# A change to a kernel

A Trainium2 kernel in raw Bass. Each change is traced through the code before it is run; then its result is given, and at the end why.

## The inputs

From the reference program:

~~~python
D_MODEL = 1024
BATCH = 1
SEQ = 256
DEPTH = 1
CHUNK = 64
N_MIXERS = 3
PLE_DIM = 256
D_FF = 4 * D_MODEL
NORM_EPS = 1e-6
SSM_GROUP = 16
SSM_GROUPS = D_MODEL // SSM_GROUP
SSM_STATE = 64
DT_MIN = 1e-3
DT_MAX = 1e-1
CONV_WIDTH = 3
FOX_HEAD_DIM = 64
FOX_HEADS = D_MODEL // FOX_HEAD_DIM
Q_BLOCK = 128
N_SSM_LAYERS = len(range(0, DEPTH, N_MIXERS))
N_CONV_LAYERS = len(range(1, DEPTH, N_MIXERS))
N_FOX_LAYERS = len(range(2, DEPTH, N_MIXERS))
DEPTH_2 = 2
GRID_W = 64
CTX_LEN = 256
HEAD_DIM = 64
BRANCH_WIDTH = D_MODEL // 2
FOURIER_GROUP_DIM = 64
FOURIER_GROUPS = BRANCH_WIDTH // FOURIER_GROUP_DIM
CONV_WIDTH_2 = BRANCH_WIDTH
CONV_KERNEL = 31
GQA_Q_HEADS = BRANCH_WIDTH // HEAD_DIM
GQA_GROUP = 4
GQA_KV_HEADS = GQA_Q_HEADS // GQA_GROUP
DIFF_QK_DIM = HEAD_DIM
DIFF_V_DIM = 2 * HEAD_DIM
DIFF_HEADS = BRANCH_WIDTH // DIFF_V_DIM
N_BRANCH = 4
FFN_HIDDEN = -(-8 * D_MODEL // (3 * 256)) * 256
ROPE_BASE = 10000.0
AXIS_ROT_DIM = HEAD_DIM // 2
EPS = 1e-6
def setup_inputs(seed=0):
    out = dict(first_inputs(seed))
    for name, value in second_inputs(seed + 1).items():
        if name != "x":
            out[name + "_2"] = value
    return out
def setup_inputs(seed=0):
    import zlib
    import numpy as np
    out = dict(_drawn_inputs(seed))
    spreads = {}
    factors = {'norm_ple': 8.0,
     'ssm_lam_re': 8.0,
     'ssm_lam_im': 2.874,
     'ssm_log_dt': 2.889,
     'ssm_b_re': 3.976,
     'ssm_b_im': 3.963,
     'ssm_c_re': 4.088,
     'ssm_c_im': 3.996,
     'norm_mix_2': 8.0,
     'conv_b_2': 8.0,
     'conv_ln_g_2': 8.0,
     'conv_ln_b_2': 8.0,
     'q_norm_2': 8.0,
     'k_norm_2': 8.0,
     'lam_q1_2': 4.267,
     'lam_k1_2': 3.067,
     'lam_q2_2': 3.862,
     'lam_k2_2': 5.504,
     'diff_norm_2': 8.0,
     'norm_ffn_2': 6.947,
     'final_norm_2': 2.908}
    for name, (base, spread) in spreads.items():
        noise = np.random.default_rng([zlib.crc32(name.encode()), seed]).standard_normal(out[name].shape)
        drawn = base * np.exp(spread * noise) if base else spread * noise
        out[name] = __import__('jax').numpy.asarray(drawn.astype(out[name].dtype))
    for name, factor in factors.items():
        out[name] = (out[name] * factor).astype(out[name].dtype)
    return out
~~~

## The kernel

This version passes the check below. Parts that the changes do not touch are left out, as marked.

~~~python
from contextlib import ExitStack, contextmanager
import numpy as np
import concourse.bass as bass
from concourse import mybir
F32 = mybir.dt.float32
F32R = mybir.dt.float32r
I32 = mybir.dt.int32
ALU = mybir.AluOpType
ACT = mybir.ActivationFunctionType
AX_X = mybir.AxisListType.X
P = 128
D = 1024
KD = D // P
# ... lines 14 to 18 left out
GROUPS, GH, STATE = 64, 16, 64
CH = 8
NCH = SEQ // CH
PAIRS = GROUPS // 2
# ... lines 23 to 31 left out
C_ID, C_DFT, C_DIM, C_ROPE, C_EYE, C_END = 0, 128, 1152, 1408, 1536, 1552
RING = 4
# ... lines 34 to 55 left out
class Tally:
    def __init__(self, eng, sem):
        self.eng, self.sem, self.n, self.it, self.per = eng, sem, 0, None, 0
    def add(self, ins):
        ins.then_inc(self.sem, 1)
        self.n += 1
        return ins
    def value(self):
        return self.n if self.it is None else self.it * self.per + self.n
    def wait(self):
        self.eng.wait_ge(self.sem, self.value())
    @contextmanager
    def loop(self, it, trips, per):
        start = self.n
        self.it, self.per = it, per
        yield
        assert self.n - start == per, (self.n - start, per)
        self.it, self.per, self.n = None, 0, start + trips * per
class Phase:
    def __init__(self, name, n, body, src, kts, cols, units=1):
        self.name, self.n, self.body, self.src, self.units = name, n, body, src, units
        self.kts, self.cols = kts, cols
def repeat(eng, trips, body, peel_first=False, peel_last=False):
# ... lines 79 to 88 left out
def build(nc, A, out):
    ctx = ExitStack()
    with ctx:
        base = [nc.sbuf_base]
        def at(name, shape, dt=F32, offset=None):
            off = base[0] if offset is None else offset
            off = (off + 31) // 32 * 32
            t = nc.alloc_sbuf_tensor_at(name, shape, dt, offset=off)
            size = 4
            for s in shape[1:]:
                size *= s
            if offset is None:
                base[0] = off + size
            return t, off, off + size
        def sb(name, shape, dt=F32):
            return at(name, shape, dt)[0]
        def sem(name):
            return ctx.enter_context(nc.semaphore(name))
        const = sb("const", [P, C_END])
        ones = sb("ones", [P, P])
# ... lines 109 to 111 left out
        sc = sb("sc", [P, KD, 2])
# ... lines 113 to 122 left out
        ident = const[:, C_ID:C_ID + P]
        gb = ctx.enter_context(nc.psum_tensor("gb", [P, 4, 512], F32))
        mb = ctx.enter_context(nc.psum_tensor("mb", [P, 4, 512], F32))
        def area(start, limit):
            o = [start]
            def take(name, shape, dt=F32):
                t, _, e = at(name, shape, dt, offset=o[0])
# ... lines 130 to 132 left out
            take.mark = o
# ... lines 134 to 138 left out
        lnat = part_a("lnat", [PAIRS, 4, P])
        sq32 = part_a("sq32", [NCH, D])
        part_b = area(arena0, arena0 + 20992)
        ksb = at("ksb", [GH, 32, P], F32, offset=part_b.mark[0])[0]
        F = part_b("F", [P, 2, 4, 2, CH, GH])
        tF = part_b("tF", [P, 8 * CH * GH])
        w1 = part_b("w1", [P, 4, 2, P])
        tE = part_b("tE", [P, 8 * (CH + 1) * GH])
        part_c = area(arena0 + 20992, arena0 + 32768)
        V = part_c("V", [P, NCH, 2, PAIRS])
        pwr = part_c("pwr", [P, CH, 2, PAIRS])
        tS = part_c("tS", [P, 3, 2, PAIRS])
        sst = part_c("sst", [NCH, 4, CH])
        part_d = area(arena0 + 32768, end)
        h32 = at("h32", [NCH, CH, D], F32, offset=part_d.mark[0])[0]
        E = part_d("E", [P, PAIRS, 2, CH + 1, GH])
        toep_at = part_d.mark[0]
        toep = part_d("toep", [P, GROUPS, P])
        hn = at("hn", [NCH, GROUPS, CH, GH], F32, offset=toep_at)[0]
        U = part_d("U", [P, GROUPS, NCH])
        s_at = part_d.mark[0]
        S = part_d("S", [P, NCH, 2, PAIRS])
        Bn = at("Bn", [P, 2, PAIRS, GH], F32, offset=s_at)[0]
        y_at = part_d.mark[0]
        ysb = part_d("ysb", [NCH, 2, CH, 8, GH])
        gainb = at("gainb", [NCH, D], F32, offset=y_at)[0]
        pw = part_d("pw", [P, CH + 1, 2, PAIRS])
# ... lines 166 to 171 stand in the diff
        part_m = area(arena1, end)
        th = part_m("th", [P, 2, 512])
        pr = part_m("pr", [P, 2, 512])
        diag = part_m("diag", [P, 4, P])
        sqr = part_m("sqr", [P, 4, 512])
        arena2 = part_m.mark[0]
# ... lines 178 to 184 left out
        assert cx_at >= part_p.mark[0]
# ... lines 186 to 189 left out
        cxnat = at("cxnat", [P, 2, D], F32, offset=cx_at)[0]
        PROBS = 6
        probs = at("probs", [P, PROBS, 512], F32, offset=arena1)[0]
        onat = at("onat", [P, 2, D], F32, offset=arena1)[0]
        sqr2 = over_pr("sqr2", [P, 4, 512])
        probt = at("probt", [P, 2, 512], F32, offset=arena1 + 12288)[0]
# ... lines 196 to 201 left out
        hid_at = part_2.mark[0]
        mix = part_2("mix", [P, KD, SEQ + CTX])
        lamv = at("lamv", [P, 4, 2 * 64], F32, offset=hid_at)[0]
        brh = part_2("brh", [P, 4, SEQ + CTX], F32R)
        brl = part_2("brl", [P, 4, SEQ + CTX], F32R)
        z_at = part_2.mark[0]
# ... lines 208 to 210 left out
        after_conv = z1.mark[0]
# ... lines 212 to 215 left out
        z2.mark[0] = after_conv
# ... lines 217 to 225 left out
        fhh = part_h("fhh", [P, FH, SEQ + CTX], F32R)
        fhl = part_h("fhl", [P, FH, SEQ + CTX], F32R)
        s_const = sem("const_loaded")
        s_nat = sem("naturals_loaded")
# ... lines 230 to 236 stand in the diff
        w_ready = sem("weights_lo_ready")
        mm_done = sem("half_block_multiplied")
        drained = [sem(f"unit_drained{i}") for i in range(2)]
        s_act = sem("act_step")
        s_dve = sem("dve_step")
        s_pool = sem("pool_step")
        s_ones = sem("ones_set")
# ... lines 244 to 258 left out
        s_E = sem("E_ready")
        s_ss = sem("squares_summed")
        s_h = sem("h_ready")
        s_U = sem("U_transposed")
# ... lines 263 to 268 stand in the diff
        s_Kd = sem("K_with_skip")
        s_T = sem("toeplitz_placed")
        s_T0 = sem("toeplitz_zeroed")
        s_Y = sem("Y_multiplied")
# ... lines 273 to 356 left out
        ada = [phase(f"ada{l}", 24, 4, lambda it, j, l=l: cols(wada[l], it * 1024 + j * 256), [KD] * 4, 256)
# ... lines 358 to 368 left out
        for l in range(LAYERS):
# ... lines 370 to 394 left out
            for half, (t0, nt, ns) in enumerate(((0, 12, (12,)), (12, 10, (8, 2)))):
# ... lines 396 to 402 left out
                q["f2", half] = phase(
                    f"ffn2_{l}{half}", 8, 4,
                    lambda it, j, t0=t0, nt=nt, f2v=f2v: f2v[:, t0:t0 + nt, bass.ds(it * 512 + j * P, P)],
                    [nt] * 4, P)
            L2.append(q)
        g0 = 0
        for p in phases:
            p.g0 = g0
            g0 += p.n
        ADA = p_glu.g0
        u0 = 0
        for p in phases[2:]:
            p.m0 = p.g0 - ADA
            p.u0 = u0
            u0 += p.n // p.units
        NBLK = g0
        kt_of = {}
        for p in phases:
            for i in range(p.n):
                kt_of[p.g0 + i] = p.kts[i % p.body]
        def rawv(slot, kt, ncol=256):
            return raw[:, slot, 0:kt * ncol].rearrange("p (k n) -> p k n", k=kt)
        def half_shape(p, j):
            return (p.kts[j], P) if p.cols == 256 else (p.kts[j] // 2, p.cols)
        def raw_half(p, j, h):
            kt, n = half_shape(p, j)
            r = rawv((p.g0 + j) % RING, p.kts[j], p.cols)
# ... lines 430 to 435 left out
        def load(sp, p, it):
            for j in range(p.body):
                g = p.g0 + j
                first = g + (it if isinstance(it, int) else 1) * p.body
# ... lines 440 to 446 stand in the diff
            if p.n > p.body:
                assert p.body % RING == 0
                eng.wait_ge(landed[g % RING], it * (p.body // RING * 16) + (g // RING + 1) * 16)
            else:
                eng.wait_ge(landed[g % RING], 16 * (g // RING + 1))
        block = ctx.enter_context(nc.Block())
        @block.sync
        def _(sp):
            sp.dma_start(const[:, :], A["consts"]).then_inc(s_const, 16)
# ... lines 456 to 464 left out
            sp.wait_ge(s_vz, 1)
            nd = 0
            for r, n, k in vec:
                sp.dma_start(vnat[r:r + k, 0, :], rows(n)).then_inc(s_nat, 16)
                nd += 1
            for l in range(LAYERS):
                sp.dma_start(vnat[0:TAPS * 4, 1 + l, :],
# ... lines 472 to 474 left out
            for n, k in vec3:
                sp.dma_start(vnat[r:r + k, 3, :], rows(n)).then_inc(s_nat, 16)
                r += k
                nd += 1
            sp.dma_start(lnat[:, 0, :], A["ssm_lam_re"][0].rearrange("(q g) p -> q (g p)", g=2)).then_inc(s_nat, 16)
            sp.dma_start(lnat[:, 1, :], A["ssm_lam_im"][0].rearrange("(q g) p -> q (g p)", g=2)).then_inc(s_nat, 16)
            sp.dma_start(lnat[:, 3, 0:2], A["ssm_log_dt"][0].rearrange("(q g) -> q g", g=2)).then_inc(s_nat, 16)
            nd += 3
            assert nd == NAT_SP
            for p in phases:
                if p.n // p.body >= 4:
                    repeat(sp, p.n // p.body, lambda it, p=p: load(sp, p, it), peel_first=(p is ada[0]))
                else:
                    for it in range(p.n // p.body):
                        load(sp, p, it)
            sp.wait_ge(s_out, 16 * 2)
# ... lines 491 to 500 left out
        def wait_drained(eng, p, it, j, more=0):
# ... lines 502 to 504 left out
        def it_min(it):
            return it if isinstance(it, int) else 0
# ... lines 507 to 515 left out
        def split_hi(act, g, h):
# ... lines 517 to 521 left out
            nc.scalar.copy(split_half(wh, p, j, h), raw_half(p, j, h)).then_inc(hi_ready, 1)
# ... lines 523 to 532 left out
        def gemm_act(act, p, evac, before=None):
            def turn(it):
                for j in range(p.body):
                    if before is not None:
                        before(it, j)
                    nxt = ahead(p, it, j)
                    if nxt is not None:
                        split_hi(act, nxt, 0)
                    evac(it, j)
                    if nxt is not None:
                        split_hi(act, nxt, 1)
# ... lines 544 to 584 left out
        def rsqrt(T1, ms, y, t, ib, total, scale, eps):
            def step(ins):
                T1.add(ins)
                T1.wait()
# ... lines 589 to 596 left out
        def rms_dve(dve, T1, n, dg, count, eps):
# ... lines 598 to 604 left out
            T1.wait()
            dve.sem_inc(s_dg, 1)
            dve.wait_ge(s_rb, n + 1)
        def squares(T1, ring, f, nf, ts, done=False):
# ... lines 609 to 611 left out
            T1.wait()
            ins = nc.vector.tensor_tensor(dst, xs, xs, ALU.mult)
            if f >= 2:
                T1.add(ins)
                T1.wait()
# ... lines 617 to 623 left out
        def operand_act(act, n, ring, shift=None):
            _, T, _ = NORMS[n]
            for k in range(KD):
                act.wait_ge(s_xn, op0[n] - KD + k + 1)
                if shift is None:
                    nc.scalar.copy(xh[:, k, 0:T], ring[:, k % 4, 0:T]).then_inc(s_xh, 1)
# ... lines 630 to 634 left out
        def norm_dve(dve, T1, n, gain, ring, dg, in_place=False, shift=None):
            _, T, _ = NORMS[n]
            rms_dve(dve, T1, n, dg, D, EPS)
            if in_place:
# ... lines 639 to 641 left out
                T1.wait()
# ... lines 643 to 684 left out
        def attend_pe(pe, l, kind):
            mine = items(l, kind)
            pe.wait_ge(s_qtc, TN[l, kind] + len(tlist(l, kind)))
            def scores(n):
                _, _, t, h, (k0, k1), c0 = ITEMS[n]
                for c in scores_of(n):
# ... lines 691 to 698 left out
                    nc.tensor.matmul(gb[:, c % 4, 0:k1 - k0], lhs, rhs, start=True, stop=True).then_inc(s_sm, 1)
# ... lines 700 to 733 left out
        def attend_act(act, l, kind):
# ... lines 735 to 745 left out
            def copies(n):
# ... lines 747 to 749 left out
                nc.scalar.copy(probt[:, n % 2, 0:nk(n)], mb[:, n % 2, 0:nk(n)]).then_inc(s_tc, 1)
# ... lines 751 to 755 left out
        def attend_dve(dve, D1, l, kind, o):
# ... lines 757 to 765 left out
            def difference(n):
# ... lines 767 to 769 left out
                D1.wait()
                D1.add(v.tensor_scalar(mx[:, 2, (c + 1) % 8:(c + 1) % 8 + 1], mx[:, 2, (c + 1) % 8:(c + 1) % 8 + 1],
                                       lamb[:, l:l + 1], None, ALU.mult))
                D1.wait()
                p0, p1 = probs[:, c % PROBS, 0:nk(n)], probs[:, (c + 1) % PROBS, 0:nk(n)]
                D1.add(v.tensor_scalar(p1, p1, mx[:, 2, (c + 1) % 8:(c + 1) % 8 + 1], None, ALU.mult))
                D1.wait()
                v.scalar_tensor_tensor(p0, p0, mx[:, 2, c % 8:c % 8 + 1], p1, ALU.mult, ALU.add).then_inc(s_wd, 1)
            def outs(n):
                _, _, t, h, _, c = ITEMS[n]
                if kind == "g":
                    D1.add(v.reciprocal(mx[:, 2, c % 8:c % 8 + 1], mx[:, 1, c % 8:c % 8 + 1]))
                    D1.wait()
# ... lines 783 to 920 left out
        def branch4(pe, l, b, before=None):
# ... lines 922 to 972 left out
        def ffn2_pe(pe, p, T):
            def turn(it):
                for j in range(p.body):
                    m, kt = p.m0 + j, p.kts[j]
                    wait_drained(pe, p, it, j)
                    o = unit_view(p, j, T)
                    for k in range(kt):
                        h, kk = divmod(k, kt // 2)
                        if kk == 0:
                            pe.wait_ge(w_ready, it * (2 * p.body) + (2 * m + h + 1))
                            H, L = split_half(wh, p, j, h), split_half(wl, p, j, h)
                        XH, XL = fhh[:, k, 0:T], fhl[:, k, 0:T]
                        nc.tensor.matmul(o, H[:, kk, :], XH, start=(k == 0), stop=False)
                        nc.tensor.matmul(o, H[:, kk, :], XL, start=False, stop=False)
                        ins = nc.tensor.matmul(o, L[:, kk, :], XH, start=False, stop=(k == kt - 1))
                        if kk == kt // 2 - 1:
                            ins.then_inc(mm_done, 1)
            repeat(pe, p.n // p.body, turn)
        def layer_act(act, l):
# ... lines 992 to 997 left out
            for s_ in range(nt // 2):
                i = s_ + 2 * l
                act.wait_ge(s_d1, i + 1)
                nc.scalar.copy(dft1[:, :, :], mb[:, :, :]).then_inc(s_d1c, 1)
# ... lines 1002 to 1004 left out
                for f in range(4):
                    nc.scalar.copy(brh[:, f, s_ * SEQ:(s_ + 1) * SEQ], mb[:, f, 0:SEQ]).then_inc(s_brh, 1)
# ... lines 1007 to 1015 left out
            for f in range(4):
                act.wait_ge(s_cs, 4 * l + f + 1)
                nc.scalar.copy(brh[:, f, 0:T], sqr2[:, f, 0:T]).then_inc(s_brh, 1)
# ... lines 1019 to 1032 left out
            for k in range(KD):
                nc.scalar.copy(xh[:, k, 0:T], mix[:, k, 0:T]).then_inc(s_mh, 1)
# ... lines 1035 to 1043 left out
        def ffn1_act(act, l, half, i, T):
# ... lines 1045 to 1059 left out
            for it in range(trips):
                for j in range(p.body):
                    nxt = ahead(p, it, j)
# ... lines 1063 to 1067 left out
        def back_act(act, l, b):
            T = layer_T(l)
            act.wait_ge(s_ott, 2 * l + b - 1)
            for f in range(4):
# ... lines 1072 to 1074 left out
                else:
                    nc.scalar.copy(brh[:, f, 0:T], src).then_inc(s_brh, 1)
        def layer_dve(dve, D1, l):
# ... lines 1078 to 1081 left out
            def step(ins):
                D1.add(ins)
                D1.wait()
# ... lines 1085 to 1102 left out
            D1.wait()
            def taps(k0, k1):
                for k in range(k0, k1):
                    for f in range(4):
# ... lines 1107 to 1112 left out
                        else:
                            dve.wait_ge(s_dve, D1.n - 3)
# ... lines 1115 to 1140 left out
            D1.wait()
            dve.sem_inc(s_cy, 1)
# ... lines 1143 to 1161 left out
            def head_norm(t_, w, ntk, gain):
# ... lines 1163 to 1169 left out
                D1.wait()
# ... lines 1171 to 1178 left out
                D1.wait()
            def rotate(t_, w):
# ... lines 1181 to 1193 left out
                D1.wait()
            def meanwhile(b, steps, share):
# ... lines 1196 to 1199 left out
                D1.wait()
                dve.sem_inc(s_qn, 1)
# ... lines 1202 to 1211 left out
            dve.sem_inc(s_oh, 1)
# ... lines 1213 to 1219 left out
            dve.sem_inc(s_qv, 1)
# ... lines 1221 to 1228 left out
            D1.wait()
# ... lines 1230 to 1234 left out
            D1.wait()
            dve.sem_inc(s_oh, 1)
            back_dve(dve, l, 3)
            branch_dve(3)
            D1.wait()
            dve.sem_inc(s_mx, 1)
# ... lines 1241 to 1264 left out
            for half in range(2):
                for i in range(1 + half):
                    p, f0 = q["f1", half, i], ffn_pair0(l, half, i)
                    t0 = 4 * 2 * i if half else 0
                    for it in range(p.n // p.body):
                        for j in range(0, p.body, 2):
# ... lines 1271 to 1278 left out
                            dve.sem_inc(drained[unit(p, j + 1)[0]], 1)
                            dve.sem_inc(s_fp, 1)
# ... lines 1281 to 1285 left out
            D1.wait()
            dve.sem_inc(s_res, 1)
# ... lines 1288 to 1300 left out
        def _(act):
# ... lines 1302 to 1309 left out
            act.dma_start(gainb[:, :], A["norm_mix"][0, :].partition_broadcast(NCH)).then_inc(s_bd, 16)
            act.dma_start(Db, A["ssm_d"][0].rearrange("(k g h) -> k g h", k=4, h=GH)
                          .partition_broadcast(GH)).then_inc(s_bd, 16)
# ... lines 1313 to 1316 left out
            nc.scalar.copy(sm[:, 0:3, :], mb[:, 1, 0:96].rearrange("p (a q) -> p a q", a=3)).then_inc(s_params, 1)
            act.wait_ge(s_params, 1)
            A1.add(nc.scalar.activation(sm[:, 3, :], sm[:, 2, :], ACT.Exp))
            A1.wait()
            act.sem_inc(s_dt, 1)
            nc.scalar.copy(vecs[:, :], mb[:, 0, :]).then_inc(s_params, 1)
            nc.scalar.copy(Ct[:, 0, :, :], mb[:, 2, :].rearrange("p (q h) -> p q h", h=GH)).then_inc(s_params, 1)
            nc.scalar.mul(Ct[:, 1, :, :], mb[:, 3, :].rearrange("p (q h) -> p q h", h=GH), -1.0).then_inc(s_params, 1)
            act.wait_ge(s_params, 4)
            A1.add(nc.scalar.activation(sc[:, :, 0:1], vecs[:, V_C:V_C + 8].rearrange("p (k o) -> p k o", o=1),
                                        ACT.Tanh, scale=0.5))
            A1.add(nc.scalar.activation(sc[:, :, 1:2], vecs[:, V_CC:V_CC + 8].rearrange("p (k o) -> p k o", o=1),
# ... lines 1329 to 1333 left out
            A1.wait()
            act.sem_inc(s_sin, 1)
            act.wait_ge(s_h32, 16)
            for j in range(CH):
                if j:
                    A1.wait()
                A1.add(nc.scalar.activation(sq32[:, :], h32[:, j, :], ACT.Square, accum_out=sst[:, 0, j:j + 1]))
            A1.wait()
            act.sem_inc(s_ss, 1)
            act.wait_ge(s_xt, 1)
            nc.scalar.copy(x[:, :, 0:SEQ], gb[:, :, :].rearrange("p b (k t) -> p (b k) t", k=2)).then_inc(s_x1, 1)
            act.wait_ge(s_pw, 1)
            for j in range(CH):
# ... lines 1347 to 1359 stand in the diff
                act.wait_ge(s_w1t, q + 1)
                if q >= 4:
# ... lines 1362 to 1369 stand in the diff
            act.wait_ge(s_T0, 1)
            for r in range(8):
                act.wait_ge(s_K, r + 1)
                if r == 4:
                    act.wait_ge(s_T, 16 * CH)
                g0_ = 8 * (r % 4)
                nc.scalar.copy(ksb[:, g0_:g0_ + 8, :].rearrange("p (g b) m -> p g b m", b=2),
# ... lines 1377 to 1390 stand in the diff
                    act.wait_ge(s_xl, d - 1)
                nc.scalar.copy(gl[:, d % 2, 0, :], yview(d)).then_inc(s_y, 1)
                nc.scalar.activation(gl[:, d % 2, 1, :], yview(d), ACT.Square).then_inc(s_y2, 1)
            def gelu_b(d):
# ... lines 1395 to 1398 left out
                nc.scalar.copy(xh[:, d, 0:SEQ], gl[:, d % 2, 3, :]).then_inc(s_xh, 1)
            for d in range(KD):
# ... lines 1401 to 1403 left out
                for b in range(2):
                    nc.scalar.copy(ysb[:, d % 2, :, b::2, :].rearrange("p j g h -> p g j h"),
                                   mb[0:NCH, 2 * (d % 2) + b, :].rearrange("p (g j h) -> p g j h", j=CH, h=GH))\
# ... lines 1407 to 1419 left out
            def relu(it, j):
# ... lines 1421 to 1424 left out
                nc.scalar.copy(hidh[:, bass.ds(it * 8 + 2 * j, 2), :], two(pr, j % 2, SEQ)).then_inc(s_rq, 1)
# ... lines 1426 to 1428 left out
            nc.scalar.copy(pth[:, :, :], mb[:, 3, :].rearrange("p (k t) -> p k t", k=2)).then_inc(s_ph, 1)
# ... lines 1430 to 1433 left out
            nc.scalar.copy(x[:, :, SEQ:SEQ + CTX], gb[:, :, :].rearrange("p b (k t) -> p (b k) t", k=2))\
# ... lines 1435 to 1447 left out
            for a in range(2):
                act.wait_ge(s_ot, a + 1)
                nc.scalar.copy(onat[:, a, :], mb[:, 2 * a:2 * a + 2, :].rearrange("p b n -> p (b n)")).then_inc(s_oc, 1)
# ... lines 1451 to 1453 left out
        def _(pool):
            nc.gpsimd.memset(vnat[:, :, :], 0.0).then_inc(s_vz, 1)
            nc.gpsimd.memset(ones[:, :], 1.0).then_inc(s_ones, 1)
            P1 = Tally(pool, s_pool)
# ... lines 1458 to 1461 left out
            for r in range(8):
                q = slice(4 * r, 4 * r + 4)
                pj = [pwr[:, :, ri, q].rearrange("p j q -> p q j").unsqueeze(3).to_broadcast([P, 4, CH, GH])
                      for ri in range(2)]
                bh = [Bb[:, ri, q, :].unsqueeze(2).to_broadcast([P, 4, CH, GH]) for ri in range(2)]
                tmp = tF[:, 0:4 * CH * GH].rearrange("p (q j h) -> p q j h", q=4, h=GH)
                if r >= 2:
                    pool.wait_ge(s_w1t, 4 * (r - 1))
                for ri, op in ((0, ALU.subtract), (1, ALU.add)):
                    Fr = F[:, r % 2, :, ri, :, :]
                    P1.add(nc.gpsimd.tensor_tensor(Fr, pj[0], bh[ri], ALU.mult))
                    P1.add(nc.gpsimd.tensor_tensor(tmp, pj[1], bh[1 - ri], ALU.mult))
                    P1.wait()
                    ins = nc.gpsimd.tensor_tensor(Fr, Fr, tmp, op)
                    if ri == 0:
                        P1.add(ins)
                        P1.wait()
                ins.then_inc(s_F, 1)
# ... lines 1480 to 1485 stand in the diff
                        m = p.m0 + j
                        for h in range(2):
                            pool.wait_ge(hi_ready, it * (2 * p.body) + (2 * m + h + 1))
                            nc.gpsimd.tensor_tensor(split_half(wl, p, j, h), raw_half(p, j, h),
                                                    split_half(wh, p, j, h).bitcast(F32), ALU.subtract)\
                                .then_inc(w_ready, 1)
                repeat(pool, p.n // p.body, turn)
        def gemm_pe(pe, p, T, X, need=None):
            def turn(it):
                for j in range(p.body):
                    m = p.m0 + j
                    kb = j % p.units
                    kt = p.kts[j]
                    if kb == 0:
                        wait_drained(pe, p, it, j)
                    g = gview(p, j, T)
                    for b in range(2):
                        pe.wait_ge(w_ready, it * (2 * p.body) + (2 * m + b + 1))
                        H, L = split_half(wh, p, j, b), split_half(wl, p, j, b)
                        for k in range(kt):
                            if need is not None and b == 0:
                                need(it, j, k)
                            XH, XL = X(j, kb * kt + k)
                            st, sp_ = kb == 0 and k == 0, kb == p.units - 1 and k == kt - 1
                            nc.tensor.matmul(g[:, b, :], H[:, k, :], XH, start=st, stop=False)
                            nc.tensor.matmul(g[:, b, :], H[:, k, :], XL, start=False, stop=False)
                            ins = nc.tensor.matmul(g[:, b, :], L[:, k, :], XH, start=False, stop=sp_)
                        ins.then_inc(mm_done, 1)
            repeat(pe, p.n // p.body, turn, peel_first=True)
# ... lines 1515 to 1520 stand in the diff
                    if a < 2 else None
            pe.wait_ge(s_ldt, 1)
            nc.tensor.transpose(mb[:, 1, 64:96], lnat[:, 2, :], ident[0:PAIRS, 0:PAIRS])
            for a in range(4):
                nc.tensor.transpose(mb[:, 0, a * P:a * P + P], vnat[:, a, :], ident)
            pe.wait_ge(s_cnat, 16 * 16)
            for ri in range(2):
                for r in range(4):
                    ins = nc.tensor.transpose(mb[:, 2 + ri, r * P:r * P + P], cnat[:, ri, r, :], ident)
            ins.then_inc(s_pt, 1)
            pe.wait_ge(s_xnat, 16)
            for k in range(KD):
                for a in range(2):
# ... lines 1534 to 1561 stand in the diff
                ins = nc.tensor.transpose(mb[:, g // 16, (g % 16) * NCH:(g % 16) * NCH + NCH],
                                          hn[:, g, :, :], ident[0:NCH, 0:NCH])
            ins.then_inc(s_U, 1)
            def w1_transposes(q):
# ... lines 1566 to 1569 left out
                for ri in range(2):
                    ins = nc.tensor.transpose(gb[:, 1 + q % 2, ri * P:ri * P + P],
                                              F[:, (q // 4) % 2, q % 4, ri, :, :], ident)
                ins.then_inc(s_w1t, 1)
            def v_products(q):
                pe.wait_ge(s_w1, q + 1)
                for ri in range(2):
                    for g in range(2):
                        c = (q % 8) * 64 + ri * 32
                        ins = nc.tensor.matmul(mb[64 * g:64 * g + 64, q // 8, c:c + NCH],
                                               w1[:, q % 4, ri, 64 * g:64 * g + 64], U[:, 2 * q + g, :],
                                               start=True, stop=True)
                ins.then_inc(s_w1u, 1)
            pe.wait_ge(s_Uc, 1)
            for q in range(PAIRS + 1):
                if q < PAIRS:
# ... lines 1586 to 1593 stand in the diff
                    pe.wait_ge(s_E, r // 2 + 1)
                if r >= 2:
                    pe.wait_ge(s_Kc, r - 1)
                for gg in range(8):
                    g = 8 * r + gg
                    q, h = g // 2, slice(64 * (g % 2), 64 * (g % 2) + 64)
                    o = mb[0:GH, 2 * (r % 2) + gg % 2, (gg // 2) * P:(gg // 2) * P + P]
# ... lines 1601 to 1611 stand in the diff
            def y_products(d):
                if d >= 2:
                    pe.wait_ge(s_Yc, 2 * (d - 1))
                for gg in range(8):
                    g = 8 * d + gg
                    q, h = g // 2, slice(64 * (g % 2), 64 * (g % 2) + 64)
                    o = mb[0:NCH, 2 * (d % 2) + gg % 2, (gg // 2) * P:(gg // 2) * P + P]
                    nc.tensor.matmul(o, U[:, g, :], toep[:, g, :], start=True, stop=False)
                    nc.tensor.matmul(o, S[h, :, 0, q], E[h, q, 0, 1:CH + 1, :], start=False, stop=False)
                    ins = nc.tensor.matmul(o, S[h, :, 1, q], E[h, q, 1, 1:CH + 1, :], start=False, stop=True)
                ins.then_inc(s_Y, 1)
            def y_transposes(d):
# ... lines 1624 to 1627 left out
                for j in range(CH):
                    ins = nc.tensor.transpose(o[:, :, j], ysb[:, d % 2, j, :, :], ident[0:NCH, 0:NCH])
# ... lines 1630 to 1637 left out
            def operand(n):
                def need(it, j, k):
                    if j == 0 and it_min(it) == 0 and isinstance(it, int):
# ... lines 1641 to 1645 left out
            def hidden(it, j, k):
                if k == 0 and isinstance(it, int):
# ... lines 1648 to 1650 left out
            for k in range(2):
                for a in range(2):
                    ins = nc.tensor.transpose(mb[:, 3, k * 256 + a * P:k * 256 + a * P + P],
                                              pnat[:, a, k * P:k * P + P], ident)
# ... lines 1655 to 1682 left out
        def _(dve):
            D1 = Tally(dve, s_dve)
            v = nc.vector
            def step(ins):
                D1.add(ins)
                D1.wait()
# ... lines 1689 to 1696 left out
            v.tensor_copy(lnat[:, 2, :].rearrange("p (g s) -> p g s", g=2),
                          lnat[:, 3, 0:2].unsqueeze(2).to_broadcast([PAIRS, 2, STATE])).then_inc(s_ldt, 1)
# ... lines 1699 to 1705 left out
            turn = 2 * np.pi
# ... lines 1707 to 1714 left out
            dve.sem_inc(s_ang, 1)
# ... lines 1716 to 1720 left out
            dve.sem_inc(s_sc, 1)
# ... lines 1722 to 1733 left out
            dve.sem_inc(s_pw, 1)
# ... lines 1735 to 1751 left out
            cf = [sm[:, k, :].unsqueeze(2).to_broadcast([P, PAIRS, GH]) for k in (15, 17)]
            tmp = tE[:, 0:PAIRS * GH].rearrange("p (q h) -> p q h", h=GH)
            cmul(Bb[:, 0, :, :], Bb[:, 1, :, :], Bn[:, 0, :, :], Bn[:, 1, :, :], cf[0], cf[1], tmp)
            dve.sem_inc(s_Bb, 1)
            rsqrt(D1, sst[:, 1, :], sst[:, 2, :], sst[:, 3, :], sst[:, 0, :], sst[:, 0, :], 1.0 / D, EPS)
            for j in range(CH):
                D1.add(v.scalar_tensor_tensor(hn[:, :, j, :], h32[:, j, :].rearrange("p (g h) -> p g h", h=GH),
                                              sst[:, 2, j:j + 1], gainb[:, :].rearrange("p (g h) -> p g h", h=GH),
                                              ALU.mult, ALU.mult))
            D1.wait()
            dve.sem_inc(s_h, 1)
            dve.wait_ge(s_params, 4)
            for r in range(4):
                q = slice(8 * r, 8 * r + 8)
                pj = [pw[:, :, ri, q].rearrange("p j q -> p q j").unsqueeze(3).to_broadcast([P, 8, CH + 1, GH])
                      for ri in range(2)]
                ch = [Ct[:, ri, q, :].unsqueeze(2).to_broadcast([P, 8, CH + 1, GH]) for ri in range(2)]
                tmp = tE[:, :].rearrange("p (q j h) -> p q j h", q=8, h=GH)
# ... lines 1770 to 1773 left out
                dve.sem_inc(s_E, 1)
            step(v.tensor_tensor(Db, Db, const[0:GH, C_EYE:C_END].unsqueeze(1).unsqueeze(1)
                                 .to_broadcast([GH, 4, 16, GH]), ALU.mult))
            D1.add(v.tensor_copy(tS[:, 0, :, :], pw[:, CH, 0, :].unsqueeze(1).to_broadcast([P, 2, PAIRS])))
# ... lines 1778 to 1798 stand in the diff
                                       vecs[:, V_BADA + 48 * l:V_BADA + 48 * l + 48].unsqueeze(2)
                                       .to_broadcast([P, 48, 2]), ALU.add))
            D1.wait()
            dve.sem_inc(s_mod, 1)
# ... lines 1803 to 1818 left out
            def gated_residual(p, T):
                trips = p.n // p.body
                def turn(it):
                    for j in range(0, p.body, 2):
                        s = (j // 2) % 2
                        wait_drained(dve, p, it, j, 1)
                        step(v.tensor_scalar(two(pr, s, T), two(th, s, T), 0.5, 0.5, ALU.mult, ALU.add))
                        multiplied(dve, p, it, j + 1)
                        b, n, per = unit(p, j + 1)
                        v.tensor_tensor(two(pr, s, T), two(pr, s, T), gview(p, j + 1, T), ALU.mult)\
                            .then_inc(drained[b], 1)
                        wait_drained(dve, p, it, j + 1, 1)
                        f = it * p.body + j
                        D1.add(v.tensor_tensor(x[:, f:f + 2, 0:T], x[:, f:f + 2, 0:T], two(pr, s, T), ALU.add))
                        squares(D1, sqr, f, 2, slice(0, T), done=(f + 2 == KD))
                for it in range(trips):
                    turn(it)
                D1.wait()
                dve.sem_inc(s_res, 1)
# ... lines 1838 to 1858 left out
            dve.sem_inc(s_res, 1)
# ... lines 1860 to 1865 left out
            dve.sem_inc(s_res, 1)
# ... lines 1867 to 1876 left out
            dve.sem_inc(s_lm, 1)
# ... lines 1878 to 1883 left out
            D1.wait()
# ... lines 1885 to 1887 left out
            dve.sem_inc(s_res, 1)
# ... lines 1889 to 1907 left out
~~~

## The check

Each version is built for the chip and then run in the instruction-level simulator with its race detector on. The run must end, and the outputs must be finite and agree with the reference within bounds. A version can fail by a data race, a semaphore race, a deadlock, NaN or inf, wrong values, a read of memory that it has not written, or a refusal by the build. The simulator fills memory that was never written with NaN and refuses most reads of bytes that still belong to an earlier tile.

## Change 1, to the kernel above

~~~diff
--- before.py
+++ after.py
@@ -166,6 +166,7 @@
         Bb = part_d("Bb", [P, 2, PAIRS, GH])
         Ct = part_d("Ct", [P, 2, PAIRS, GH])
         sm = part_d("sm", [P, 24, PAIRS])
+        adac = at("adac", [P, 2, 2, 256], F32, offset=part_d.mark[0])[0]
         gl = part_d("gl", [P, 2, 4, SEQ])
         adat = part_d("adat", [2, 2, 256])
         Db = x[0:GH, 0:4, SEQ:SEQ + 256].rearrange("p k (g h) -> p k g h", h=GH)
@@ -230,7 +231,9 @@
         s_h32 = sem("x_by_chunk_loaded")
         s_bd = sem("b_and_broadcasts_loaded")
         landed = [sem(f"landed{i}") for i in range(RING)]
-        ada_used = sem("ada_block_used")
+        ada_pe = sem("ada_block_multiplied")
+        ada_dve = sem("ada_block_summed")
+        s_dr = sem("ada_sums_reduced")
         s_ac = sem("ada_block_copied")
         s_at = sem("ada_block_transposed")
         hi_ready = sem("weights_hi_ready")
@@ -263,6 +266,7 @@
         s_Uc = sem("U_copied")
         s_V = sem("V_multiplied")
         s_Vc = sem("V_copied")
+        s_sk = sem("scan_constants_ready")
         s_S = sem("states_ready")
         s_K = sem("K_multiplied")
         s_Kc = sem("K_copied")
@@ -440,7 +444,7 @@
                 if first >= ADA + RING:
                     sp.wait_ge(w_ready, it * (2 * p.body) + 2 * (g - RING - ADA + 1))
                 elif first >= RING:
-                    sp.wait_ge(ada_used, it * p.body + (g - RING + 1))
+                    sp.wait_ge(ada_dve if j % 2 else ada_pe, it * 2 + ((g - RING) // 2 + 1))
                 sp.dma_start(rawv(g % RING, p.kts[j], p.cols), p.src(it, j)).then_inc(landed[g % RING], 16)
         def has_landed(eng, p, it, j):
             g = p.g0 + j
@@ -1347,13 +1351,13 @@
                 A1.add(nc.scalar.copy(pwr[:, j, :, :], pw[:, CH - 1 - j, :, :]))
             A1.wait()
             act.sem_inc(s_pwr, 1)
-            def ada_copy(it, c):
-                act.wait_ge(ada_used, it * 4 + (c + 1))
-                if c + it_min(it) >= 2:
-                    act.wait_ge(s_at, it * 4 + (c - 1))
-                nc.scalar.copy(adat[:, c % 2, :], gb[0:2, 3, 0:256]).then_inc(s_ac, 1)
-            for j in range(4):
-                ada_copy(0, j)
+            def ada_copy(it, t):
+                act.wait_ge(ada_pe, it * 2 + (t + 1))
+                if t >= 2:
+                    act.wait_ge(s_at, it * 2 + (t - 1))
+                nc.scalar.copy(adat[:, t % 2, :], gb[0:2, 3, 0:256]).then_inc(s_ac, 1)
+            for t in range(3):
+                ada_copy(0, t)
             act.wait_ge(s_U, 1)
             nc.scalar.copy(U[:, :, :], mb[:, :, :].rearrange("p b (g c) -> p (b g) c", c=NCH)).then_inc(s_Uc, 1)
             for q in range(PAIRS):
@@ -1362,8 +1366,8 @@
                     act.wait_ge(s_w1u, q - 3)
                 nc.scalar.copy(w1[:, q % 4, :, :], gb[:, 1 + q % 2, 0:256].rearrange("p (r m) -> p r m", r=2))\
                     .then_inc(s_w1, 1)
-                if q % 2:
-                    ada_copy(0, 4 + q // 2)
+                if q % 4 == 3 and q >= 16:
+                    ada_copy(0, 3 + (q - 16) // 4)
             act.wait_ge(s_w1u, PAIRS)
             nc.scalar.copy(V[:, :, :, :].rearrange("p c r q -> p q r c"),
                            mb[:, :, :].rearrange("p b (q r c) -> p (b q) r c", r=2, c=NCH)).then_inc(s_Vc, 1)
@@ -1377,14 +1381,15 @@
                                mb[0:GH, 2 * (r % 2):2 * (r % 2) + 2, :].rearrange("p b (g m) -> p g b m", m=P))\
                     .then_inc(s_Kc, 1)
                 if r % 4 == 3:
-                    act.wait_ge(s_Kd, r + 1)
+                    act.wait_ge(s_Kd, r // 4 + 1)
                     for ji in range(CH):
                         act.dma_start(toep[GH * ji:GH * ji + GH, 32 * (r // 4):32 * (r // 4) + 32, GH * ji:P],
                                       ksb[:, :, 0:P - GH * ji]).then_inc(s_T, 16)
-                ada_copy(0, 20 + r)
-            with act.Fori(1, 6) as it:
-                for j in range(4):
-                    ada_copy(it, 24 + j)
+                if r < 5:
+                    ada_copy(0, 7 + r)
+            with act.Fori(0, 6) as it:
+                for h in range(2):
+                    ada_copy(it, 12 + h)
             def gelu_a(d):
                 act.wait_ge(s_Yt, d + 1)
                 if d >= 2:
@@ -1480,6 +1485,23 @@
                 pool.wait_ge(s_F, r + 1)
             pool.wait_ge(s_U, 1)
             nc.gpsimd.memset(toep[:, :, :], 0.0).then_inc(s_T0, 1)
+            pool.wait_ge(s_sk, 1)
+            pool.wait_ge(s_Vc, 1)
+            g = nc.gpsimd
+            def last_step():
+                P1.wait()
+                pool.wait_ge(s_Vc, 1)
+            with pool.Fori(0, NCH - 1) as c, P1.loop(c, NCH - 1, 5):
+                cur, nxt = S[:, bass.ds(c, 1), :, :], S[:, bass.ds(c + 1, 1), :, :]
+                P1.add(g.tensor_tensor(tS[:, 2:3, 0, :], cur[:, :, 1, :], tS[:, 1:2, 0, :], ALU.mult))
+                P1.add(g.tensor_tensor(tS[:, 2:3, 1, :], cur[:, :, 0, :], tS[:, 1:2, 1, :], ALU.mult))
+                P1.add(g.tensor_tensor(nxt, cur, tS[:, 0:1, :, :], ALU.mult))
+                last_step()
+                P1.add(g.tensor_tensor(nxt, nxt, V[:, bass.ds(c, 1), :, :], ALU.add))
+                last_step()
+                P1.add(g.tensor_tensor(nxt, nxt, tS[:, 2:3, :, :], ALU.add))
+                last_step()
+            pool.sem_inc(s_S, 1)
             for p in phases[2:]:
                 def turn(it, p=p):
                     for j in range(p.body):
@@ -1515,6 +1537,7 @@
         @block.tensor
         def _(pe):
             pe.wait_ge(s_const, 16)
+            pe.wait_ge(s_ones, 1)
             pe.wait_ge(s_nat, 16 * NAT_SP)
             for a in range(3):
                 nc.tensor.transpose(mb[:, 1, 32 * a:32 * a + 32], lnat[:, a, :], ident[0:PAIRS, 0:PAIRS]) \
@@ -1534,28 +1557,40 @@
                     ins = nc.tensor.transpose(gb[:, k // 2, (k % 2) * 256 + a * P:(k % 2) * 256 + a * P + P],
                                               xnat[:, a, k * P:k * P + P], ident)
             ins.then_inc(s_xt, 1)
-            def ada_transposes(it, c):
-                pe.wait_ge(s_ac, it * 4 + (c + 1))
+            def ada_transposes(it, t):
+                pe.wait_ge(s_ac, it * 2 + (t + 1))
                 for b in range(2):
-                    ins = nc.tensor.matmul(gb[:, 0, bass.ds(it * 16 + (4 * c + 2 * b), 2)],
-                                              adat[:, c % 2, b * P:b * P + P], ident[0:2, 0:2], start=True, stop=True)
-                ins.then_inc(s_at, 1)
-            def ada_block(l, it, j):
-                p, c = ada[l], 24 * l + j
+                    nc_ = nc.tensor.matmul(gb[:, 0, bass.ds(it * 16 + (8 * t + 2 * b), 2)],
+                                           adat[:, t % 2, b * P:b * P + P], ident[0:2, 0:2], start=True, stop=True)
+                nc_.then_inc(s_at, 1)
+            def ada_reduce(it, t):
+                pe.wait_ge(ada_dve, it * 2 + (t + 1))
+                for b in range(2):
+                    for s in range(2):
+                        ins = nc.tensor.matmul(gb[:, 0, bass.ds(it * 16 + (8 * t + 4 + 2 * b + s), 1)],
+                                               adac[:, t % 2, s, b * P:b * P + P], ones[:, 0:1],
+                                               start=True, stop=True)
+                ins.then_inc(s_dr, 1)
+            def ada_pair(l, it, h):
+                p, t, j = ada[l], 12 * l + h, 2 * h
                 has_landed(pe, p, it, j)
-                if c + it_min(it):
-                    pe.wait_ge(s_ac, it * 4 + c)
+                if t + it_min(it):
+                    pe.wait_ge(s_ac, it * 2 + t)
                 W = rawv((p.g0 + j) % RING, KD)
                 for k in range(KD):
                     ins = nc.tensor.matmul(gb[0:2, 3, 0:256], sc[:, k, :], W[:, k, :],
                                            start=(k == 0), stop=(k == KD - 1))
-                ins.then_inc(ada_used, 1)
-                if c + it_min(it):
-                    ada_transposes(it, c - 1)
+                ins.then_inc(ada_pe, 1)
+                if t + it_min(it):
+                    ada_transposes(it, t - 1)
+                if isinstance(it, int) and 2 * it + t == 3:
+                    ada_reduce(0, 0)
+                if not isinstance(it, int) or 2 * it + t >= 3:
+                    ada_reduce(it, t - 2)
             pe.wait_ge(s_sc, 1)
             pe.wait_ge(s_x1, 1)
-            for j in range(4):
-                ada_block(0, 0, j)
+            for t in range(3):
+                ada_pair(0, t // 2, t % 2)
             pe.wait_ge(s_h, 1)
             pe.wait_ge(s_params, 4)
             for g in range(GROUPS):
@@ -1586,8 +1621,9 @@
                     w1_transposes(q)
                 if q:
                     v_products(q - 1)
-                if q % 2 and q < PAIRS:
-                    ada_block(0, 1 + q // 8, (q // 2) % 4)
+                if q % 4 == 3 and 16 <= q < PAIRS:
+                    t = 3 + (q - 16) // 4
+                    ada_pair(0, t // 2, t % 2)
             pe.wait_ge(s_Vc, 1)
             for r in range(8):
                 if r % 2 == 0:
@@ -1601,11 +1637,14 @@
                     nc.tensor.matmul(o, Bb[h, 0, q, :], E[h, q, 0, 0:CH, :], start=True, stop=False)
                     ins = nc.tensor.matmul(o, Bb[h, 1, q, :], E[h, q, 1, 0:CH, :], start=False, stop=True)
                 ins.then_inc(s_K, 1)
-                ada_block(*((0, 5, r) if r < 4 else (1, 0, r - 4)))
-            with pe.Fori(1, 6) as it:
-                for j in range(4):
-                    ada_block(1, it, j)
-            ada_transposes(0, 47)
+                if r < 5:
+                    ada_pair(0, (7 + r) // 2, (7 + r) % 2)
+            with pe.Fori(0, 6) as it:
+                for h in range(2):
+                    ada_pair(1, it, h)
+            ada_transposes(0, 23)
+            ada_reduce(0, 22)
+            ada_reduce(0, 23)
             pe.wait_ge(s_S, 1)
             pe.wait_ge(s_T, 16 * CH * 2)
             pe.wait_ge(s_Kc, 8)
@@ -1778,21 +1817,40 @@
             D1.add(v.tensor_scalar(tS[:, 1, 0, :], pw[:, CH, 1, :], -1.0, None, ALU.mult))
             D1.add(v.tensor_copy(tS[:, 1, 1, :], pw[:, CH, 1, :]))
             step(v.memset(S[:, 0, :, :], 0.0))
-            dve.wait_ge(s_Vc, 1)
-            with dve.Fori(0, NCH - 1) as c, D1.loop(c, NCH - 1, 5):
-                cur, nxt = S[:, bass.ds(c, 1), :, :], S[:, bass.ds(c + 1, 1), :, :]
-                D1.add(v.tensor_tensor(tS[:, 2:3, 0, :], cur[:, :, 1, :], tS[:, 1:2, 0, :], ALU.mult))
-                D1.add(v.tensor_tensor(tS[:, 2:3, 1, :], cur[:, :, 0, :], tS[:, 1:2, 1, :], ALU.mult))
-                step(v.tensor_tensor(nxt, cur, tS[:, 0:1, :, :], ALU.mult))
-                step(v.tensor_tensor(nxt, nxt, V[:, bass.ds(c, 1), :, :], ALU.add))
-                step(v.tensor_tensor(nxt, nxt, tS[:, 2:3, :, :], ALU.add))
-            dve.sem_inc(s_S, 1)
-            for r in range(8):
-                dve.wait_ge(s_Kc, r + 1)
-                g0_ = 8 * (r % 4)
-                v.tensor_tensor(ksb[:, g0_:g0_ + 8, 0:GH], ksb[:, g0_:g0_ + 8, 0:GH],
-                                Db[:, r // 2, 8 * (r % 2):8 * (r % 2) + 8, :], ALU.add).then_inc(s_Kd, 1)
-            dve.wait_ge(s_at, 48)
+            dve.sem_inc(s_sk, 1)
+            def ada_sums(l):
+                p = ada[l]
+                def turn(it, off=0):
+                    for h in range(2):
+                        t, j = 12 * l + 2 * off + h, 2 * h + 1
+                        g = p.g0 + j + 4 * off
+                        dve.wait_ge(landed[g % RING], it * 16 + (g // RING + 1) * 16)
+                        if t >= 2:
+                            dve.wait_ge(s_dr, it * 2 + (t - 1))
+                        W = rawv((p.g0 + j) % RING, KD)
+                        for k in range(KD):
+                            for s in range(2):
+                                a, w, c = adac[:, t % 2, s, :], W[:, k, :], sc[:, k, s:s + 1]
+                                if k == 0:
+                                    D1.add(v.tensor_scalar(a, w, c, None, ALU.mult))
+                                    continue
+                                dve.wait_ge(s_dve, D1.value() - 1)
+                                ins = v.scalar_tensor_tensor(a, w, c, a, ALU.mult, ALU.add)
+                                if k < KD - 1 or s == 0:
+                                    D1.add(ins)
+                        ins.then_inc(ada_dve, 1)
+                turn(0)
+                with dve.Fori(0, 5) as it, D1.loop(it, 5, 4 * KD - 2):
+                    turn(it, 1)
+            ada_sums(0)
+            for r in range(2):
+                dve.wait_ge(s_Kc, 4 * r + 4)
+                v.tensor_tensor(ksb[:, :, 0:GH].rearrange("p (a g) h -> p a g h", a=2),
+                                ksb[:, :, 0:GH].rearrange("p (a g) h -> p a g h", a=2),
+                                Db[:, 2 * r:2 * r + 2, :, :], ALU.add).then_inc(s_Kd, 1)
+            ada_sums(1)
+            dve.wait_ge(s_at, 24)
+            dve.wait_ge(s_dr, 24)
             for l in range(LAYERS):
                 D1.add(v.tensor_tensor(mod[:, l, :, :],
                                        gb[:, 0, 96 * l:96 * l + 96].rearrange("p (c s) -> p c s", s=2),
~~~

### Trace

1. Hunks in order.
   - `adac` [P,2,2,256] is placed at the offset where `gl` then starts.
   - `ada_used` becomes `ada_pe` and `ada_dve`; `s_dr` and `s_sk` are new.
   - The ring wait in `load` goes by block parity.
   - Act: `ada_copy` counts pairs t. Copies sit before `s_U`, at q=19,23,27,31, after r=0..4, then in a loop. The `s_Kd` wait is now `r // 4 + 1`.
   - Pool takes over the 31-step scan on `S`, `V`, `tS` and raises `s_S`.
   - PE: an `s_ones` wait, `ada_reduce`, and `ada_pair` in place of `ada_block`, with gb banks 0 and 3.
   - DVE: the scan is removed. `ada_sums(0)`, two skip additions on `ksb`, `ada_sums(1)`, and waits for 24 on `s_at` and `s_dr` are added.

2. Space for `adac`. It takes 2·2·256·4 = 4096 bytes per partition, inside `gl` (2·4·256·4 = 8192). `gl` is first written in `gelu_a` after `s_Yt`, which PE reaches after `ada_reduce(0, 23)`. PE matmuls complete in program order, so the `adac` reads have ended by then. Whether an omitted tensor shares these bytes is not shown.

3. Ring waits. Block 4 (it=1, j=0): `it * 2 + ((0-4)//2+1)` = 2-1 = 1 on `ada_pe`, and block 0 is pair 0. Block 5: (1-4)//2+1 = -1, giving 1 on `ada_dve`. Blocks 6 and 7 give 2. Block 24 in `ada[1]`, it=0: 20//2+1 = 11, and block 20 is pair 10. Last, block 47: it=5, j=3, g=27, 10+12 = 22; block 43 is pair 21, count 22. Each slot waits for its own consumer.

4. Columns in gb bank 0. Even block 2t goes to `8 * t + 2 * b`, odd block 2t+1 to `8 * t + 4 + 2 * b + s`. Pair 3 is called as (it=1, t=1) and reduces (1,-1): column 16-8+4 = 12, which is global pair 1, with `adac` slot -1%2 = 1. Pair 23's odd block ends at column 184+4+3 = 191. The index arithmetic closes. `ones[:, 0:1]` is filled by Pool before `s_ones`, which PE now waits for first.

5. Pool scan. Is every operand legal and ordered? `S`, `V` and `tS` are SBUF, so the ban on Pool touching PSUM is not met. `tS[0:2]` and `S[:,0]` come from DVE before `s_sk` (the final `step` waits for all of them), and `V` from Act at `s_Vc`. In a trip the first three operations write disjoint bytes, and each `last_step` waits for everything counted. The count is 5 per trip, 155 in total. The next trip reads `nxt` only after that wait. `s_S` follows the last wait. Closed.

6. DVE tally. Per h: k=0 adds 2, k=1..6 add 12, k=7 adds 1, so 15; two give 30 = 4·8-2. The wait at (k,s), `D1.value() - 1`, covers the update two instructions back, which wrote the same `a`. At k=7, s=1 the (7,0) update is not itself waited for before `ada_dve` rises. VectorE is strict FIFO by the Trainium skill's ScalarE and VectorE queue description, although the same skill's VectorE page says its DRAIN is no visibility fence. The unchanged `dve.wait_ge(s_dve, D1.n - 3)` also counts increments in issue order. A mild doubt remains, but not one that decides this case.

7. Early progress. PE pairs 0, 1 and 2 use blocks 0, 2 and 4; block 4 needs only `ada_pe` 1. Pair 3 at q=19 uses block 6, which sits behind block 5 on SP and so needs `ada_dve` 1. DVE sums 0 and 1 need no `s_dr`, so both finish. Pair 3 reduces 0 and 1, leaving `s_dr` = 2. From there pair t reduces t-2, so after pair t `s_dr` = t-1. DVE sum t waits for `s_dr` ≥ t-1. Sum 4 waits for 3, supplied by pair 4 at q=23. Sum 6 waits for 5, from pair 6 at q=31. So DVE sum t cannot start before PE has issued pair t's reduction.

8. The r loop, the tightest place. PE places pair 7+r after K products r. Act places `ada_copy(0, 7 + r)` at the end of trip r.
   - r=0: pair 7 waits `s_ac` ≥ 7, supplied by copy 6 at q=31. `s_dr` becomes 6.
   - r=1: pair 8 waits `s_ac` ≥ 8 (copy 7, after r=0). `s_dr` 7.
   - r=2: pair 9, `s_ac` ≥ 9, `s_dr` 8.
   - r=3: pair 10, `s_ac` ≥ 10 (copy 9, after Act's r=2). `s_dr` 9.
   - r=4: K products need `s_Kc` ≥ 3, available. Pair 11 then executes `pe.wait_ge(s_ac, it * 2 + t)` with it=5, t=1, so it needs 11. The eleventh increment comes from copy 10.

9. Can Act issue copy 10? It is the `r < 5` line of trip r=3. Before it in the same trip stands `if r % 4 == 3: act.wait_ge(s_Kd, r // 4 + 1)`, so Act needs `s_Kd` ≥ 1. Copying K for r=3 has already raised `s_Kc` to 4, so that part is met.

10. Who raises `s_Kd`? Only DVE's `for r in range(2)` loop, placed after `ada_sums(0)` has been issued in full. Its last sum is l=0, loop trip it=4, off=1, h=1: t = 0+2+1 = 3, and the wait is `it * 2 + (t - 1)` = 8+2 = 10 on `s_dr`. By step 8 `s_dr` is 9 after pair 10. The tenth increment is `ada_reduce(5, -1)` inside pair 11, after that pair's `s_ac` wait.

11. The cycle: DVE sum 11 waits for `s_dr` 10; PE pair 11, which would give it, waits for `s_ac` 11; Act copy 10, which would give that, stands behind `s_Kd` 1; DVE gives `s_Kd` only after sum 11. Could another increment break it? `s_ac` rises only in `ada_copy`, `s_dr` only in `ada_reduce`, `s_Kd` only in the skip addition. PE, Act and DVE each follow their own stream, and no timing moves copy 10 ahead of the Act wait. In the removed code DVE served `s_Kd` without any ada work in front of it.

12. Weighing. The cycle occurs on every schedule, at r=3 on Act and r=4 on PE, well before any output. The doubt of step 6 is only possible, and the hidden aliasing of step 2 rests on unseen lines. The forecast is a three-engine deadlock over `s_dr`, `s_ac` and `s_Kd`.

Verdict before the run: it deadlocks (chance of passing: 3 in 100).

### Result

The version deadlocked.

~~~text
DeadlockException: Deadlock detected!
simulate(): machine quiescent with 43 timeline(s) still parked — deadlock:
  core 0 I-17375: parked on SemWait { wait: SyncWait { sync_type: semaphore, id: 110, ant_name: Some("ada_sums_reduced"), wait_mode: sem_ge_reg, wait_value: None, wait_reg: Some("DVE_tmp_17372") }, receive_overhead_ns: 7 }
  core 0 I-21087: parked on SemWait { wait: SyncWait { sync_type: semaphore, id: 108, ant_name: Some("ada_block_multiplied"), wait_mode: sem_ge_reg, wait_value: None, wait_reg: Some("SP_tmp_219") }, receive_overhead_ns: 0 }
  core 0 I-3759: parked on SemWait { wait: SyncWait { sync_type: semaphore, id: 113, ant_name: Some("weights_hi_ready"), wait_mode: sem_ge_reg, wait_value: None, wait_reg: Some("Pool_tmp_3756") }, receive_overhead_ns: 35 }
  core 0 I-5412: parked on SemWait { wait: SyncWait { sync_type: semaphore, id: 111, ant_name: Some("ada_block_copied"), wait_mode: sem_ge_imm, wait_value: Some(11), wait_reg: None }, receive_overhead_ns: 29 }
[cut]
~~~

## Trying a fix

Step 11 found this cycle. The message's `ada_block_copied` 11 is PE pair 11; `ada_sums_reduced` is DVE's wait for 10. Copy 10 behind Act's `s_Kd` wait closes the cycle. The repair tried here issues it first; the message is cut before any Act entry.

~~~diff
--- before.py
+++ after.py
@@ -1381,4 +1381,6 @@
                                mb[0:GH, 2 * (r % 2):2 * (r % 2) + 2, :].rearrange("p b (g m) -> p g b m", m=P))\
                     .then_inc(s_Kc, 1)
+                if r < 5:
+                    ada_copy(0, 7 + r)
                 if r % 4 == 3:
                     act.wait_ge(s_Kd, r // 4 + 1)
@@ -1386,6 +1388,4 @@
                         act.dma_start(toep[GH * ji:GH * ji + GH, 32 * (r // 4):32 * (r // 4) + 32, GH * ji:P],
                                       ksb[:, :, 0:P - GH * ji]).then_inc(s_T, 16)
-                if r < 5:
-                    ada_copy(0, 7 + r)
             with act.Fori(0, 6) as it:
                 for h in range(2):
~~~

Copy 10 needs only `ada_pe` 11 and `s_at` 9, both available by PE's r=3. Pair 11 then raises `s_dr` to 10, sum 11 ends, and the skip addition gives `s_Kd` 1. At r=7 no ada sum stands before `s_Kd` 2, and the final pairs keep the same spacing. No count or byte changes. Remaining risks are the unwaited (7,0) update before `ada_dve` and unseen aliasing of `adac`; both seem modest. Chance of passing: 77 in 100.

The patched version passed the check.

The run confirms that issuing `ada_copy(0, 7 + r)` ahead of the `s_Kd` wait cures the cycle; the patched version was not run on a chip. It adds no wait and gives up nothing: the toeplitz DMAs of r=3 already depended on `s_Kd`, which needs pair 11. A pass does not prove the unwaited (7,0) update or the unseen bytes around `adac`. The try says that at r=7 no ada sum stands before `s_Kd` 2. That is too wide: all of `ada_sums(0)` stands before both skip additions, and it has ended by `s_Kd` 1. No ada sum stands between the two additions, so the wait at r=7 makes no second cycle.

## Why change 1 failed

The rule comes from the code: each engine runs its own stream in order, and a semaphore wait passes only when its count is reached. A copy that another engine needs must therefore not stand behind a wait that can be satisfied only after that engine has had the copy. A wait for something that the engine does before it needs the copy is harmless if that work needs nothing queued behind the wait, directly or through a third engine. Before the change DVE's skip additions waited only for `s_Kc`, so the same Act order was harmless. A chip would hang too, since the same waits have no other source of increments; not run.

The trace in hindsight. The forecast was right, by the real cause. Steps 8 to 10 decided it, and their counts for `s_ac`, `s_dr` and `s_Kd` recount correctly.

Step 7 is too wide in one place: "DVE sum t cannot start before PE has issued pair t's reduction". Sum 2 waits for `s_dr` 1, and pair 2 issues no reduction; pair 3 supplies it. Sums 0 and 1 need none. The statement holds from t=3, so the cycle stands.

Step 2 left possible aliasing of `adac` to omitted lines, and step 6 left a mild doubt about the (7,0) update on DVE. The patched version keeps both, and the simulator reported neither; that settles nothing about a chip.

To carry over. When work with its own handshake is interleaved into several engines' streams, follow each older wait back to what raises its count: check that the work another engine needs is not queued behind a wait that can be satisfied, directly or through a third engine, only after that engine has had the work.
